# The FFN up-projection GEMM in layer 1: paired high/low activation layout, a wide moving operand over two PSUM banks, and its evacuation

A Trainium2 kernel in Tile, reviewed for correctness before it was run.

## The reference

~~~python
import math
import jax, jax.numpy as jnp
from jax import lax
import numpy as np
D_MODEL = 1024
BATCH = 1
SEQ = 256
DEPTH = 2
N_MIXERS = 2
N_HEADS = 8
HEAD_DIM = D_MODEL // N_HEADS
ATTN_WIDTH = N_HEADS * HEAD_DIM
BLOCK = 256
TOPK_BLOCKS = 3
QUERY_CHUNK = 32
CONV_WIDTH = 3
D_FF = int(math.ceil((8 * D_MODEL / 3) / 256) * 256)
N_ATTN_LAYERS = (DEPTH + 1) // 2
N_CONV_LAYERS = DEPTH // 2
EPS = 1e-6
kernel_name = "hybrid_moba_shortconv_adaln"
def rms_norm(x, gain):
    xf = x.astype(jnp.float32)
    y = xf * lax.rsqrt(jnp.mean(xf * xf, axis=-1, keepdims=True) + EPS)
    return (y * gain.astype(jnp.float32)).astype(x.dtype)
def modulate(x, gain, shift, scale):
    return rms_norm(x, gain) * (1 + scale[:, None, :]) + shift[:, None, :]
def moba_attention(h, w_qkv, w_o, q_gain, k_gain):
    B, S, _ = h.shape
    qkv = (h @ w_qkv).reshape(B, S, 3, N_HEADS, HEAD_DIM).transpose(2, 0, 3, 1, 4)
    q = rms_norm(qkv[0], q_gain) * (HEAD_DIM ** -0.5)
    k = rms_norm(qkv[1], k_gain)
    v = qkv[2]
    n_blocks = -(-S // BLOCK)
    pad = n_blocks * BLOCK - S
    kp = jnp.pad(k, ((0, 0), (0, 0), (0, pad), (0, 0)))
    vp = jnp.pad(v, ((0, 0), (0, 0), (0, pad), (0, 0)))
    k_blocks = kp.reshape(B, N_HEADS, n_blocks, BLOCK, HEAD_DIM)
    v_blocks = vp.reshape(B, N_HEADS, n_blocks, BLOCK, HEAD_DIM)
    k_mean = jnp.mean(k_blocks.astype(jnp.float32), axis=3).astype(k.dtype)
    n_sel = min(TOPK_BLOCKS, n_blocks)
    bi = jnp.arange(B)[:, None, None, None]
    hi = jnp.arange(N_HEADS)[None, :, None, None]
    blk_ids = jnp.arange(n_blocks)
    def chunk(ci):
        q0 = ci * QUERY_CHUNK
        nb = q0 // BLOCK
        qc = lax.dynamic_slice_in_dim(q, q0, QUERY_CHUNK, axis=2)
        k_own = lax.dynamic_slice_in_dim(kp, nb * BLOCK, BLOCK, axis=2)
        v_own = lax.dynamic_slice_in_dim(vp, nb * BLOCK, BLOCK, axis=2)
        route = jnp.einsum('bhqd,bhnd->bhqn', qc, k_mean).astype(jnp.float32)
        route = jnp.where(blk_ids < nb, route, -jnp.inf)
        _, idx = lax.top_k(route, n_sel)
        k_sel = k_blocks[bi, hi, idx]
        v_sel = v_blocks[bi, hi, idx]
        qpos = q0 + jnp.arange(QUERY_CHUNK)
        kpos = nb * BLOCK + jnp.arange(BLOCK)
        s_own = jnp.einsum('bhqd,bhkd->bhqk', qc, k_own).astype(jnp.float32)
        s_own = jnp.where(kpos[None, :] <= qpos[:, None], s_own, -jnp.inf)
        s_sel = jnp.einsum('bhqd,bhqjkd->bhqjk', qc, k_sel).astype(jnp.float32)
        slot_ok = jnp.arange(n_sel) < nb
        s_sel = jnp.where(slot_ok[:, None], s_sel, -jnp.inf)
        s_sel = s_sel.reshape(B, N_HEADS, QUERY_CHUNK, n_sel * BLOCK)
        p = jax.nn.softmax(jnp.concatenate([s_own, s_sel], axis=-1), axis=-1).astype(v.dtype)
        p_own = p[..., :BLOCK]
        p_sel = p[..., BLOCK:].reshape(B, N_HEADS, QUERY_CHUNK, n_sel, BLOCK)
        return (jnp.einsum('bhqk,bhkd->bhqd', p_own, v_own)
                + jnp.einsum('bhqjk,bhqjkd->bhqd', p_sel, v_sel))
    o = lax.map(chunk, jnp.arange(S // QUERY_CHUNK))
    o = o.transpose(1, 0, 3, 2, 4).reshape(B, S, ATTN_WIDTH)
    return o @ w_o
def short_conv(h, w_in, conv_w, w_out):
    S = h.shape[1]
    b_gate, c_gate, u = jnp.split(h @ w_in, 3, axis=-1)
    u = c_gate * u
    up = jnp.pad(u, ((0, 0), (CONV_WIDTH - 1, 0), (0, 0)))
    y = sum(conv_w[j] * up[:, j:j + S] for j in range(CONV_WIDTH))
    return (b_gate * y) @ w_out
def swiglu(h, w_gate_up, w_down):
    g, u = jnp.split(h @ w_gate_up, 2, axis=-1)
    return (jax.nn.silu(g) * u) @ w_down
def setup_inputs(seed: int = 0) -> dict:
    key = jax.random.key(seed)
    ks = jax.random.split(key, 16)
    f32 = jnp.float32
    nrm = lambda k, shape, s: (jax.random.normal(k, shape, f32) * s)
    return {
        "x": nrm(ks[0], (BATCH, SEQ, D_MODEL), 1.0),
        "c": nrm(ks[1], (BATCH, D_MODEL), 1.0),
        "w_ada": nrm(ks[2], (DEPTH, D_MODEL, 6 * D_MODEL), 0.5 * D_MODEL ** -0.5),
        "b_ada": nrm(ks[3], (DEPTH, 6 * D_MODEL), 0.02),
        "norm_mix": 1.0 + nrm(ks[4], (DEPTH, D_MODEL), 0.02),
        "norm_ffn": 1.0 + nrm(ks[5], (DEPTH, D_MODEL), 0.02),
        "w_qkv": nrm(ks[6], (N_ATTN_LAYERS, D_MODEL, 3 * ATTN_WIDTH), D_MODEL ** -0.5),
        "w_o": nrm(ks[7], (N_ATTN_LAYERS, ATTN_WIDTH, D_MODEL), ATTN_WIDTH ** -0.5),
        "q_gain": 1.0 + nrm(ks[8], (N_ATTN_LAYERS, HEAD_DIM), 0.02),
        "k_gain": 1.0 + nrm(ks[9], (N_ATTN_LAYERS, HEAD_DIM), 0.02),
        "w_in": nrm(ks[10], (N_CONV_LAYERS, D_MODEL, 3 * D_MODEL), D_MODEL ** -0.5),
        "conv_w": nrm(ks[11], (N_CONV_LAYERS, CONV_WIDTH, D_MODEL), CONV_WIDTH ** -0.5),
        "w_out": nrm(ks[12], (N_CONV_LAYERS, D_MODEL, D_MODEL), D_MODEL ** -0.5),
        "w_gate_up": nrm(ks[13], (DEPTH, D_MODEL, 2 * D_FF), D_MODEL ** -0.5),
        "w_down": nrm(ks[14], (DEPTH, D_FF, D_MODEL), D_FF ** -0.5),
    }
def reference(x, c, w_ada, b_ada, norm_mix, norm_ffn, w_qkv, w_o, q_gain, k_gain,
              w_in, conv_w, w_out, w_gate_up, w_down):
    sc = jax.nn.silu(c)
    for i in range(DEPTH):
        mod = sc @ w_ada[i] + b_ada[i]
        sh_m, sc_m, g_m, sh_f, sc_f, g_f = jnp.split(mod, 6, axis=-1)
        h = modulate(x, norm_mix[i], sh_m, sc_m)
        j = i // N_MIXERS
        if i % N_MIXERS == 0:
            y = moba_attention(h, w_qkv[j], w_o[j], q_gain[j], k_gain[j])
        else:
            y = short_conv(h, w_in[j], conv_w[j], w_out[j])
        x = x + g_m[:, None, :] * y
        h = modulate(x, norm_ffn[i], sh_f, sc_f)
        x = x + g_f[:, None, :] * swiglu(h, w_gate_up[i], w_down[i])
    return x
_drawn_inputs = setup_inputs
def setup_inputs(seed=0):
    import zlib
    import numpy as np
    out = dict(_drawn_inputs(seed))
    spreads = {}
    factors = {'norm_mix': 4.619, 'norm_ffn': 6.491, 'q_gain': 8.0, 'k_gain': 8.0}
    for name, (base, spread) in spreads.items():
        noise = np.random.default_rng([zlib.crc32(name.encode()), seed]).standard_normal(out[name].shape)
        drawn = base * np.exp(spread * noise) if base else spread * noise
        out[name] = __import__('jax').numpy.asarray(drawn.astype(out[name].dtype))
    for name, factor in factors.items():
        out[name] = (out[name] * factor).astype(out[name].dtype)
    return out
~~~

## The kernel before

This version passed the check below.

~~~python
from contextlib import ExitStack
import concourse.bass as bass
import concourse.tile as tile
from concourse import mybir
from concourse._compat import with_exitstack
from concourse.masks import make_identity
F32 = mybir.dt.float32
F32R = mybir.dt.float32r
BF16 = mybir.dt.bfloat16
AF = mybir.ActivationFunctionType
ALU = mybir.AluOpType
AX = mybir.AxisListType
P = 128
S = 256
D = 1024
KD = D // P
H = 8
HD = 128
DEPTH = 2
D_FF = 2816
KF = D_FF // P
CW = 256
EPS = 1e-6
MASKED = -1e30
SH_M, SC_M, G_M, SH_F, SC_F, G_F = range(6)
N_COLS = DEPTH * 48 + 58 + KD
@with_exitstack
def trunk_kernel(ctx: ExitStack, tc: tile.TileContext, out_in, x_t, cols_in, scale_in, shift_in, ada_in, qk_rows, kv_in,
                 o_in, in_in, gu_in, down_in, out_f):
    nc = tc.nc
    const = ctx.enter_context(tc.tile_pool(name="const", bufs=1))
    wpool = ctx.enter_context(tc.tile_pool(name="wpool", bufs=1))
    act = ctx.enter_context(tc.tile_pool(name="act", bufs=1))
    tmp = ctx.enter_context(tc.tile_pool(name="tmp", bufs=2))
    psum = ctx.enter_context(tc.tile_pool(name="psum", bufs=1, space=bass.MemoryType.PSUM))
    def ps_gemm(name):
        return psum.tile([P, 2, CW], F32, tag="gemm", name=name, bufs=4)
    def ps_misc(name):
        return psum.tile([P, 512], F32, tag="misc", name=name, bufs=2)
    def ps_alt2(name):
        return psum.tile([P, 2, CW], F32, tag="alt", name=name, bufs=2)
    def ps_alt(name):
        return psum.tile([P, 512], F32, tag="alt", name=name, bufs=2)
    cols = const.tile([P, N_COLS], F32, name="cols")
    nc.sync.dma_start(cols, cols_in)
    b_cols, v_cols, c_cols = cols[:, :DEPTH * 48], cols[:, DEPTH * 48:N_COLS - KD], cols[:, N_COLS - KD:]
    ident = const.tile([P, P], F32, name="ident")
    make_identity(nc, ident)
    one = const.tile([P, 1], F32, name="one")
    nc.vector.memset(one, 1.0)
    one_b = const.tile([P, 1], BF16, name="one_b")
    nc.vector.memset(one_b, 1.0)
    firsts = const.tile([P, 1], F32, name="firsts")
    nc.vector.memset(firsts, 0.0)
    for g in range(4):
        nc.vector.memset(firsts[32 * g:32 * g + 1], 1.0)
    inv_d = const.tile([P, 1], F32, name="inv_d")
    nc.vector.memset(inv_d, 1.0 / D)
    eps = const.tile([P, 1], F32, name="eps")
    nc.vector.memset(eps, EPS)
    causal = const.tile([P, P], F32, name="causal")
    nc.gpsimd.memset(causal, 0.0)
    nc.gpsimd.affine_select(out=causal, in_=causal, pattern=[[-1, P]], compare_op=ALU.is_ge, fill=MASKED, base=0,
                            channel_multiplier=1)
    mask_r = const.tile([P, P], F32R, name="mask_r")
    ident_r = const.tile([P, P], F32R, name="ident_r")
    sc = const.tile([P, KD], F32, name="sc")
    def load(src, n, name):
        wf = wpool.tile([P, 8, CW], F32, tag="wf", name=name, bufs=5)
        flat = wf.rearrange("p k c -> p (k c)")[:, :n]
        nc.sync.dma_start(flat, src)
        return flat
    def prep(src, nk, name, early=False):
        wf = load(src, nk * CW, "wf_" + name).rearrange("p (k c) -> p k c", c=CW)
        wh = wpool.tile([P, 8, CW], F32R, tag="wh", name="wh_" + name, bufs=3)
        wl = wpool.tile([P, 8, CW], F32R, tag="wl", name="wl_" + name, bufs=3)
        half = nk // 2
        for a, b in ((0, half), (half, nk)):
            with tc.high_priority(400 if early and a == 0 else 0):
                nc.scalar.activation(wh[:, a:b], wf[:, a:b], AF.Copy)
                nc.vector.tensor_sub(wl[:, a:b], wf[:, a:b], wh[:, a:b].bitcast(F32))
        return wh, wl
    mod = const.tile([P, DEPTH * 48], F32, name="mod")
    c_all = const.tile([P, D], F32, name="c_all")
    def ada_sum(dst, w, name):
        t = tmp.tile([P, D], F32, tag="prod", name="prod_" + name, bufs=1)
        nc.vector.scalar_tensor_tensor(t, w, 1.0, c_all, op0=ALU.mult, op1=ALU.mult, accum_out=dst)
    def ada_piece(l, part, i):
        w = load(ada_in[l, part, i], 2 * D, f"wa_{l}_{part}_{i}").rearrange("p (n d) -> p n d", d=D)
        for n in range(2):
            ada_sum(mcol(l, part, 2 * i + n), w[:, n], f"{l}_{part}_{i}_{n}")
        if i == 3:
            m = mod[:, l * 48 + part * KD:][:, :KD]
            nc.vector.tensor_add(m, m, b_cols[:, l * 48 + part * KD:][:, :KD])
            if part in (SC_M, SC_F):
                g = v_cols[:, (0 if part == SC_M else 16) + l * KD:][:, :KD]
                nc.vector.scalar_tensor_tensor(m, m, 1.0, g, op0=ALU.add, op1=ALU.mult)
    def mcol(l, part, k):
        i = l * 48 + part * KD + k
        return mod[:, i:i + 1]
    def ada_first(m):
        return tuple(wpool.tile([P, 8, CW], F32, tag="wf", name=f"wa0_{t}{m}", bufs=5)
                     .rearrange("p k c -> p (k c)").rearrange("p (n d) -> p n d", n=2) for t in ("sh", "sc"))
    def load_first(tiles, src, k):
        nc.sync.dma_start(tiles[:, k % 2], src[k])
    def first_rows(k):
        wf = wpool.tile([P, 8, CW], F32, tag="wf", name=f"wf_qk_{k}", bufs=5)
        flat = wf.rearrange("p k c -> p (k c)")
        n = D if k else D // 2
        for cs in (slice(0, n), slice(n, D + D // 2)):
            nc.sync.dma_start(flat[:, cs], qk_rows[k][:, cs])
        return wf
    def room(tag, n, name, dtype=F32):
        size = {"al": KF * S + 16, "ah": KF * S, "zh": KD * (S + 32), "zl": KD * (S + 2)}.get(tag, KD * S)
        return act.tile([P, size], dtype, tag=tag, name=name)[:, 16 if tag == "al" else 0:][:, :n]
    def pair_rows(flat):
        return flat.rearrange("p (k s) -> p k s", s=S)
    def new_pair(tag, name, nk):
        return tuple(pair_rows(room(tag + p, nk * S, name + p, F32R)) for p in "hl")
    room("al", 1, "first_al")
    xT = act.tile([P, KD, S], F32, name="xT")
    hs = new_pair("h", "m0", KD)
    room("ah", 1, "first_ah")
    x_tok = room("zh", 2 * D, "x_tok").rearrange("p (t d) -> p t d", d=D)
    for t in range(2):
        nc.sync.dma_start(x_tok[:, t], x_t[:, t])
    shifts, scales = ada_first(0)
    load_first(scales, scale_in, 0)
    load_first(shifts, shift_in, 0)
    wf = first_rows(0)
    qg = const.tile([P, 1], F32, name="qg")
    kg = v_cols[:, 57:58]
    def conv_col(j, k):
        return v_cols[:, 32 + j * KD + k:][:, :1]
    chunks = []
    def add(key, src, nk=KD):
        chunks.append(("w", key, src, nk))
    def ada(l, part):
        return [("a", l, part, i) for i in range(4)]
    def mix(adas, ws, skip=0):
        done = 0
        for i, w in enumerate(ws):
            chunks.append(w)
            want = (len(adas) * max(i + 1 - skip, 0)) // (len(ws) - skip)
            chunks.extend(adas[done:want])
            done = want
    def w(key, src, nk=KD):
        return ("w", key, src, nk)
    qkv = []
    for n, t in ((1, "k"), (2, "v")):
        for j in range(2 if t == "k" else 0, 4):
            qkv.append(w((t, j), kv_in[n * 4 + j - 6]))
    qkv += [w(("o", j), o_in[j]) for j in range(4)]
    adas = ada(0, G_M) + ada(0, SC_F) + ada(0, SH_F)
    for i, ch in enumerate(qkv):
        chunks.append(ch)
        chunks.extend(a for a, at in zip(adas, (2, 2, 2, 2, 4, 4, 4, 4, 7, 7, 8, 8)) if at == i)
    def ffn_chunks(l):
        gu, dn = [], []
        for j in range(KF // 2):
            gu.append(w(("g", l, j), gu_in[l, j]))
            gu.append(w(("u", l, j), gu_in[l, KF // 2 + j]))
        for j in range(4):
            for i, (a, n) in enumerate(((0, 8), (8, 8), (16, 6))):
                dn.append(w(("d", l, j, i), down_in[l, j][:, a * CW:(a + n) * CW], n))
        return gu, dn
    gu, dn = ffn_chunks(0)
    mix(ada(0, G_F) + ada(1, SH_M) + ada(1, SC_M), gu, 4)
    mix(ada(1, G_M) + ada(1, SC_F), dn)
    cin = []
    for j in range(4):
        for n, t in ((1, "cg"), (2, "cu"), (0, "cb")):
            cin.append(w((t, j), in_in[n * 4 + j]))
    late = dict(zip((6, 8, 10, 12), ada(1, SH_F)))
    for i, ch in enumerate(cin + [w(("co", j), out_in[j]) for j in range(4)]):
        chunks.append(ch)
        if i in late:
            chunks.append(late[i])
    gu, dn = ffn_chunks(1)
    mix(ada(1, G_F), gu, 4)
    mix([], dn)
    ready = {}
    pos = [0]
    order = [i for i, ch in enumerate(chunks) if ch[0] == "w"]
    place = {chunks[i][1]: n for n, i in enumerate(order)}
    AHEAD = 2
    first_two = [(t, l, 0) for t in "gu" for l in range(2)] + [("cg", 0), ("cu", 0)]
    def produce(upto):
        while pos[0] < len(chunks) and pos[0] <= upto:
            ch = chunks[pos[0]]
            if ch[0] == "a":
                ada_piece(*ch[1:])
            else:
                ready[ch[1]] = prep(ch[2], ch[3], "_".join(map(str, ch[1])), ch[1] in first_two)
            pos[0] += 1
    def get(key):
        n = place[key]
        produce(order[min(n + AHEAD, len(order) - 1)])
        return ready.pop(key)
    def mm3(ps, lhs, rhs, first, last, cut=0):
        (ah, al), (bh, bl) = lhs, rhs
        nc.tensor.matmul(ps, ah, bh, start=first, stop=False, skip_group_check=True)
        nc.tensor.matmul(ps, ah, bl, start=False, stop=False, skip_group_check=True)
        for a, b in ((0, cut), (cut, S)) if cut else ((0, None),):
            nc.tensor.matmul(ps[:, a:b], al, bh[:, a:b], start=False, stop=last, skip_group_check=True)
    def feat_gemm(parts, xs, nk, cuts=()):
        cuts = list(cuts)
        xh, xl = xs
        for k in range(nk):
            for ps, (wh, wl) in parts:
                for o in range(2):
                    cs = slice(o * P, (o + 1) * P)
                    mm3(ps[:, o], (wh[:, k, cs], wl[:, k, cs]), (xh[:, k], xl[:, k]),
                        k == 0 and o == 0, k == nk - 1, cuts.pop(0) if o and k % 2 and cuts else 0)
    def tok_gemm(parts, xs, nk, between={}):
        xh, xl = xs
        for k in range(nk):
            for fn, *args in between.get(k, ()):
                fn(*args)
            for ps, (wh, wl) in parts:
                for t in range(2):
                    ts = slice(t * P, (t + 1) * P)
                    mm3(ps[:, t], (xh[:, k, ts], xl[:, k, ts]), (wh[:, k], wl[:, k]),
                        k == 0 and t == 0, k == nk - 1)
    RAW = KD * (S + 2)
    def wide_pair(name):
        flat = [room("z" + p, RAW, name + p, F32R) for p in "hl"]
        return (tuple(f[:, :KD * S].rearrange("p (k s) -> p k s", s=S) for f in flat),
                tuple(f.rearrange("p (k s) -> p k s", s=S + 2) for f in flat))
    def raw_in(pair):
        flat = [t.rearrange("p k s -> p (k s)") for t in pair]
        return tuple(f[:, KF * S - RAW:].rearrange("p (k s) -> p k s", s=S + 2) for f in flat)
    def rstd_rows(r, name):
        ps = ps_misc(name)
        for t in range(2):
            nc.tensor.transpose(ps[:, t * P:(t + 1) * P], r[:, t:t + 1].to_broadcast([P, P]), ident)
        return ps[:, :S]
    def modulated_tile(hs, l, sh, scl, rows, k, name):
        t = tmp.tile([P, S], F32, tag="t", name="t_" + name, bufs=3)
        nc.vector.scalar_tensor_tensor(t, xT[:, k], mcol(l, scl, k), rows, op0=ALU.mult, op1=ALU.mult)
        nc.scalar.activation(hs[0][:, k], t, AF.Identity, bias=mcol(l, sh, k))
        nc.vector.scalar_tensor_tensor(hs[1][:, k], t, mcol(l, sh, k), hs[0][:, k].bitcast(F32),
                                       op0=ALU.add, op1=ALU.subtract)
    def modulated(l, sh, scl, rows, name):
        hs = new_pair("h", name, KD)
        for k in range(KD):
            modulated_tile(hs, l, sh, scl, rows, k, f"{name}_{k}")
        return hs
    class Norm:
        def __init__(self, name, l, sh, scl, raw):
            self.name, self.n, self.l, self.sh, self.scl, self.raw = name, 0, l, sh, scl, raw
        def square(self, k):
            sq = tmp.tile([P, S], F32, tag="sq", name=f"sq_{self.name}_{k}", bufs=2)
            nc.scalar.activation(sq, xT[:, k], AF.Square)
            if self.n == 0:
                self.sum = sq
            elif self.n == 1:
                s = tmp.tile([P, S], F32, tag="ssum", name=f"ss_{self.name}_{k}", bufs=1)
                nc.vector.tensor_add(s, self.sum, sq)
                self.sum = s
            else:
                nc.vector.tensor_add(self.sum, self.sum, sq)
            self.n += 1
        def operand(self, k):
            rh, rl = self.raw
            a = mcol(self.l, self.scl, k)
            nc.scalar.activation(rh[:, k, :S], xT[:, k], AF.Copy, scale=a)
            nc.vector.scalar_tensor_tensor(rl[:, k, :S], xT[:, k], a, rh[:, k, :S].bitcast(F32), op0=ALU.mult,
                                           op1=ALU.subtract)
            if k == (4 if self.sh == SH_F else 0):
                i = self.l * 48 + self.sh * KD
                sh = mod[:, i:i + KD].unsqueeze(2).to_broadcast([P, KD, 2])
                nc.scalar.activation(rh[:, :, S:], sh, AF.Copy)
                nc.vector.tensor_sub(rl[:, :, S:], sh, rh[:, :, S:].bitcast(F32))
        def rstd(self):
            ps = ps_misc("ms_" + self.name)
            for t in range(2):
                ts = slice(t * P, (t + 1) * P)
                nc.tensor.matmul(ps[:, t:t + 1], self.sum[:, ts], inv_d, start=True, stop=True)
            sd = tmp.tile([P, 2], F32, tag="sd", name="sd_" + self.name)
            r = tmp.tile([P, 2], F32, tag="rs", name="rs_" + self.name)
            with tc.high_priority(400):
                nc.scalar.activation(sd, ps[:, :2], AF.Sqrt, bias=eps)
                nc.vector.reciprocal(r, sd)
            self.r = r
        def rows(self):
            rows = tmp.tile([P, S], F32, tag="rrow", name="rrow_" + self.name, bufs=1)
            rr = rstd_rows(self.r, "rr_" + self.name)
            with tc.high_priority(400):
                nc.scalar.activation(rows, rr, AF.Copy)
            return rows
    def residual(ps, l, gate, k):
        nc.vector.scalar_tensor_tensor(xT[:, k], ps, mcol(l, gate, k), xT[:, k], op0=ALU.mult, op1=ALU.add)
    def out_proj(keys, xs, l, gate, done, between={}):
        groups = [[0, 1], [2], [3]] if len(keys[0]) == 1 else [[j] for j in range(4)]
        for js in groups:
            pss = {(j, o): psum.tile([P, S], F32, tag="gemm", name=f"op_{keys[j][0][0][0]}_{l}_{j}_{o}", bufs=4)
                   for j in js for o in range(2)}
            base = 0
            total = sum(nk for _, nk in keys[0])
            for i, (_, nk) in enumerate(keys[0]):
                ws = {j: get(keys[j][i][0]) for j in js}
                tiles = [(j, o, k) for j in js for o in range(2) for k in range(nk)]
                if js[0] == 0:
                    tiles.sort(key=lambda t: t[2])
                last = None
                for j, o, k in tiles:
                    if js[0] == 0 and k != last:
                        last = k
                        for fn, *args in between.get(k, ()):
                            fn(*args)
                    wh, wl = ws[j]
                    cs = slice(o * P, (o + 1) * P)
                    mm3(pss[j, o], (wh[:, k, cs], wl[:, k, cs]), (xs[0][:, base + k], xs[1][:, base + k]),
                        base + k == 0, base + k == total - 1)
                base += nk
            with tc.high_priority(400):
                ks = [[2 * j + o] for j, o in pss]
                ks = [sum(ks, [])] if js[0] == 3 else ks
                pss = {2 * j + o: ps for (j, o), ps in pss.items()}
                for group in ks:
                    for k in group:
                        residual(pss[k], l, gate, k)
                    for fn in done:
                        for k in group:
                            fn(k)
    def split(dst, k, src, name, psum_src=False):
        nc.scalar.activation(dst[0][:, k], src, AF.Copy)
        nc.vector.tensor_sub(dst[1][:, k], src, dst[0][:, k].bitcast(F32))
    def settle(name):
        ps = ps_misc("settle_" + name)
        for i in range(2):
            nc.tensor.matmul(ps[:, i:i + 1], one_b.to_broadcast([P, P]), one_b, start=True, stop=True, skip_group_check=True)
    def raw_gemm(keys, norm, name):
        raw = norm.raw
        pss = [[psum.tile([P, S + 2], F32, tag=tag, name=f"raw_{name}_{i}{o}", bufs=n) for o in range(2)]
               for i, (tag, n) in enumerate((("gemm", 4), ("alt", 2)))]
        ws = [get(k) for k in keys]
        for k in range(KD):
            if k == 3:
                norm.rstd()
            if k == 4:
                rows = norm.rows()
                with tc.high_priority(400):
                    hs = modulated(norm.l, norm.sh, norm.scl, rows, name)
            for ps, (wh, wl) in zip(pss, ws):
                for o in range(2):
                    cs = slice(o * P, (o + 1) * P)
                    mm3(ps[o], (wh[:, k, cs], wl[:, k, cs]), (raw[0][:, k], raw[1][:, k]), k == 0, k == KD - 1)
        settle(name)
        res = []
        for i, tag in enumerate("sa"):
            y = tmp.tile([P, 2, S], F32, tag=tag, name=f"rawy_{name}_{i}")
            b = tmp.tile([P, 2], F32, tag="rawb", name=f"rawb_{name}_{i}")
            for o in range(2):
                nc.vector.tensor_copy(b[:, o:o + 1], pss[i][o][:, S:S + 1])
                nc.vector.tensor_mul(y[:, o], pss[i][o][:, :S], rows)
            res.append((y, b))
        return res[0], res[1], hs
    def ffn(l, norm, av, done):
        for j in range(KF // 2):
            if j == 0:
                (s, bs), (a, ba), hs = raw_gemm([("g", l, j), ("u", l, j)], norm, f"f{l}")
                for o in range(2):
                    nc.scalar.activation(s[:, o], s[:, o], AF.Silu, bias=bs[:, o:o + 1])
                    nc.vector.scalar_tensor_tensor(a[:, o], a[:, o], ba[:, o:o + 1], s[:, o], op0=ALU.add,
                                                   op1=ALU.mult)
            else:
                pg, pu = ps_gemm(f"pg_{l}_{j}"), ps_gemm(f"pu_{l}_{j}")
                feat_gemm([(pg, get(("g", l, j)))], hs, KD, (128, 64, 192, 96) if (l, j) == (0, 1) else ())
                feat_gemm([(pu, get(("u", l, j)))], hs, KD)
                s = tmp.tile([P, 2, S], F32, tag="s", name=f"s_{l}_{j}")
                nc.scalar.activation(s, pg, AF.Silu)
                a = tmp.tile([P, 2, S], F32, tag="a", name=f"a_{l}_{j}")
                nc.vector.tensor_mul(a, s, pu)
            split(av, slice(2 * j, 2 * j + 2), a, f"{l}_{j}")
        out_proj([[(("d", l, j, i), n) for i, n in enumerate((8, 8, 6))] for j in range(4)], av, l, G_F, done)
    def mod_sums(w, name):
        n = w.shape[1]
        ps = ps_misc("mod_ps_" + name)[:, :n * P]
        for k in range(KD):
            g = 32 * (k % 4)
            nc.tensor.matmul(ps[g:g + 32].rearrange("p (n c) -> p n c", c=P), sc[:, k:k + 1].to_broadcast([P, 32]),
                             w[:, :, k * P:(k + 1) * P], start=k < 4, stop=k >= 4, skip_group_check=True,
                             tile_position=(0, g))
        y = tmp.tile([P, 2 * P], F32, tag="t", name="mod_y_" + name, bufs=3)[:, :n * P]
        nc.scalar.activation(y, ps, AF.Copy)
        return y
    def mod_columns(y, name):
        ps = ps_misc(f"mod_c_{name}")
        n = y.shape[1] // P
        for i in range(n):
            nc.tensor.matmul(ps[:, i:i + 1], y[:, i * P:(i + 1) * P], firsts, start=True, stop=True)
        return ps[:, :n]
    def shift_columns(y, k):
        ps = mod_columns(y, f"sh{k}")
        for n in range(ps.shape[1]):
            nc.scalar.activation(mcol(0, SH_M, k + n), ps[:, n:n + 1], AF.Identity,
                                 bias=b_cols[:, SH_M * KD + k + n:][:, :1])
    def scale_of(m, k, sums):
        nc.vector.scalar_tensor_tensor(m, sums, b_one[:, k:k + 1], v_cols[:, k:k + 1], op0=ALU.add, op1=ALU.mult)
    def scale_column(w, k):
        m = mcol(0, SC_M, k)
        ada_sum(m, w, f"sc{k}")
        scale_of(m, k, m)
    def normed(k):
        t = tmp.tile([P, S], F32, tag="t", name=f"t_m0_{k}", bufs=3)
        nc.vector.scalar_tensor_tensor(t, xT[:, k], mcol(0, SC_M, k), rows0, op0=ALU.mult, op1=ALU.mult)
        return t
    def h_operand(k, t):
        nc.scalar.activation(hs[0][:, k], t, AF.Identity, bias=mcol(0, SH_M, k))
        nc.vector.scalar_tensor_tensor(hs[1][:, k], t, mcol(0, SH_M, k), hs[0][:, k].bitcast(F32),
                                       op0=ALU.add, op1=ALU.subtract)
    def w_part(wf, ops, a, b):
        wh, wl = ops
        nc.scalar.activation(wh[:, a:b], wf[:, a:b], AF.Copy)
        nc.vector.tensor_sub(wl[:, a:b], wf[:, a:b], wh[:, a:b].bitcast(F32))
    def w_operands(k, wf):
        ops = (wpool.tile([P, 8, CW], F32R, tag="wh", name=f"wh_qk_{k}", bufs=3),
               wpool.tile([P, 8, CW], F32R, tag="wl", name=f"wl_qk_{k}", bufs=3))
        w_part(wf, ops, 0, 2)
        return ops
    def operands(k, t, wf, ops):
        h_operand(k, t)
        w_part(wf, ops, 2, 4)
        w_part(wf, ops, 4, 6)
    def first_products(k, ops, js):
        wh, wl = ops
        for j in js:
            for t in range(2):
                ts = slice(t * P, (t + 1) * P)
                if j < 4:
                    lhs, rhs = (wh[:, j, ts], wl[:, j, ts]), (hs[0][:, k], hs[1][:, k])
                else:
                    lhs, rhs = (hs[0][:, k, ts], hs[1][:, k, ts]), (wh[:, j], wl[:, j])
                mm3(accs[j][:, t], lhs, rhs, k == 0 and t == 0, k == KD - 1)
    accs = [ps_gemm(f"pq_{j}") for j in range(4)] + [ps_alt2(f"pk_{j}") for j in range(2)]
    def keep_warm(n):
        ps = ps_misc("warm")
        for _ in range(n):
            nc.tensor.matmul(ps[:, :2 * P].rearrange("p (n c) -> p n c", c=P), ident_r,
                             ident_r.unsqueeze(1).to_broadcast([P, 2, P]), start=True, stop=True, skip_group_check=True)
    def turn_x(i, room):
        ps = room(f"xT_{i}").rearrange("p (k s) -> p k s", s=S)
        for k in range(2):
            for t in range(2):
                nc.tensor.transpose(ps[:, k, t * P:(t + 1) * P], x_tok[:, t, (2 * i + k) * P:][:, :P], ident)
        return ps
    with tc.manual_schedule(engines={mybir.EngineType.PE, mybir.EngineType.DVE, mybir.EngineType.Activation}):
        nc.vector.tensor_copy(ident_r, ident)
        nc.vector.tensor_copy(mask_r, causal)
        std = const.tile([P, 2], F32, name="std0")
        nc.scalar.activation(std[:, :1], eps, AF.Silu)
        keep_warm(4)
        nc.scalar.activation(sc, c_cols, AF.Silu)
        nc.scalar.activation(std[:, :1], eps, AF.Sqrt)
        b_one = const.tile([P, KD], F32, name="b_one")
        nc.vector.tensor_scalar(b_one, b_cols[:, SC_M * KD:][:, :KD], 1.0, None, op0=ALU.add)
        nc.vector.tensor_scalar(qg, v_cols[:, 56:57], HD ** -0.5, None, op0=ALU.mult)
        c_ps = [ps_alt(f"c_ps_{i}") for i in range(2)]
        for k in range(KD):
            nc.tensor.matmul(c_ps[k // 4][:, k % 4 * P:][:, :P], sc[:, k:k + 1].to_broadcast([P, P]), ident, start=True,
                             stop=True)
        keep_warm(6)
        sq = room("zl", RAW, "sq0")
        ssq = const.tile([P, 2], F32, name="ssq0")
        nc.scalar.activation(sq[:, :D], x_tok[:, 0], AF.Square, accum_out=ssq[:, 0:1])
        nc.vector.scalar_tensor_tensor(sq[:, D:2 * D], x_tok[:, 1], 1.0, x_tok[:, 1], op0=ALU.mult, op1=ALU.mult,
                                       accum_out=ssq[:, 1:2])
        for i in range(2):
            nc.scalar.activation(c_all[:, i * 512:(i + 1) * 512], c_ps[i], AF.Copy)
        nc.scalar.activation(std, ssq, AF.Sqrt, bias=eps, scale=1.0 / D)
        rstd0 = const.tile([P, 2], F32, name="rstd0")
        nc.vector.reciprocal(rstd0, std)
        x_ps = turn_x(0, ps_alt)
        nc.vector.tensor_copy(xT[:, 0:2], x_ps)
        y = mod_sums(scales[:, 0:1], "sc0")
        rr0 = rstd_rows(rstd0, "rr_0")
        rows0 = tmp.tile([P, S], F32, tag="rrow", name="rows0", bufs=1)
        nc.scalar.activation(rows0, rr0, AF.Copy)
        ps = mod_columns(y, "sc0")
        scale_of(mcol(0, SC_M, 0), 0, ps)
        y = mod_sums(shifts[:, 0:1], "sh0")
        x_ps = turn_x(1, ps_alt)
        t = normed(0)
        nc.vector.tensor_copy(xT[:, 2:4], x_ps)
        ops = w_operands(0, wf)
        shift_columns(y, 0)
        x_ps = [turn_x(i, ps_alt) for i in (2, 3)]
        operands(0, t, wf, ops)
        for i in range(2):
            nc.scalar.activation(xT[:, 4 + 2 * i:6 + 2 * i], x_ps[i], AF.Copy)
        for k in range(KD):
            n = k + 1
            if n < KD:
                if n % 2 == 0:
                    shifts, scales = ada_first(n // 2)
                    load_first(shifts, shift_in, n)
                    load_first(shifts, shift_in, n + 1)
                elif n == 1:
                    load_first(shifts, shift_in, 1)
                load_first(scales, scale_in, n)
                wf = first_rows(n)
            ja, jb = ((2, 3), (1, 2), (1, 4), (0, 3))[min(k, 3)]
            sums = n < KD and (n == 1 or n % 2 == 0)
            first_products(k, ops, range(0, ja))
            if sums:
                y = mod_sums(shifts[:, 1:2] if n == 1 else shifts, f"sh{n}")
            if n < KD:
                scale_column(scales[:, n % 2], n)
            first_products(k, ops, range(ja, jb))
            if n < KD:
                ops_n = w_operands(n, wf)
                if sums:
                    shift_columns(y, n)
                t = normed(n)
            first_products(k, ops, range(jb, 6))
            if n < KD:
                operands(n, t, wf, ops_n)
                ops = ops_n
    qT = room("ah", 2 * H * S, "qkT").rearrange("p (a h s) -> p a h s", a=2, h=H)
    vp = room("al", 2 * D + H * 3 * P, "vp")
    v_sb = vp[:, :2 * D].rearrange("p (t d) -> p t d", d=D)
    probs = vp[:, 2 * D:].rearrange("p (h s) -> p h s", s=3 * P)
    rq = const.tile([P, 2, 2, 4], F32, name="rq")
    def tok_rstd(dst, src, name):
        ss = tmp.tile([P, 4], F32, tag="ss", name="ss_" + name)
        for t in range(2):
            for h in range(2):
                sq = tmp.tile([P, HD], F32, tag="sqh", name=f"sqh_{name}_{t}{h}")
                nc.scalar.activation(sq, src[:, t, h * HD:(h + 1) * HD], AF.Square,
                                     accum_out=ss[:, 2 * t + h:2 * t + h + 1])
        sd = tmp.tile([P, 4], F32, tag="sd4", name="sd_" + name)
        nc.scalar.activation(sd, ss, AF.Sqrt, bias=eps, scale=1.0 / HD)
        nc.vector.reciprocal(dst, sd)
    turned, prob = {}, {}
    q_sq = {}
    def q_features(j, src):
        q_sq[j] = tmp.tile([P, 2, CW], F32, tag="s", name=f"qsq_{j}")
        nc.scalar.activation(q_sq[j], src, AF.Square)
        nc.vector.tensor_scalar(qT[:, 0, 2 * j:2 * j + 2], src, qg, None, op0=ALU.mult)
    def q_sums(ps, a):
        for g in range(4):
            nc.tensor.matmul(ps[32 * g:32 * g + 32, a], one.to_broadcast([P, 32]), q_sq[2 * a + g // 2][:, g % 2],
                             start=True, stop=True, skip_group_check=True, tile_position=(0, 32 * g))
    def q_rstd(src):
        y = tmp.tile([P, 2, S], F32, tag="s", name="q_y")
        nc.scalar.activation(y, src, AF.Copy)
        ps = ps_misc("q_cols")
        for a in range(2):
            for t in range(2):
                nc.tensor.transpose(ps[:, (2 * a + t) * P:][:, :P], y[:, a, t * P:(t + 1) * P], ident)
        sd = tmp.tile([P, 2, 2, 4], F32, tag="sdq", name="sd_q", bufs=1)
        nc.scalar.activation(sd, ps.rearrange("p (a t g r) -> p a t g r", a=2, t=2, r=32)[:, :, :, :, 0], AF.Sqrt,
                             bias=eps, scale=1.0 / HD)
        nc.vector.reciprocal(rq, sd)
    def to_features(j, src):
        tk = tmp.tile([P, 2, CW], F32, tag="s", name=f"tk_{j}")
        rk = tmp.tile([P, 4], F32, tag="rk", name=f"rk_{j}")
        tok_rstd(rk, src, f"{j}")
        for t in range(2):
            for h in range(2):
                cs = slice(h * HD, (h + 1) * HD)
                nc.scalar.activation(tk[:, t, cs], src[:, t, cs], AF.Copy, scale=rk[:, 2 * t + h:2 * t + h + 1])
        turned[j] = tk
    def turn(j):
        tk = turned.pop(j)
        pt = ps_misc(f"pt_{j}")
        for h in range(2):
            for t in range(2):
                nc.tensor.transpose(pt[:, h * S + t * P:][:, :P], tk[:, t, h * HD:(h + 1) * HD], ident)
        nc.scalar.activation(qT[:, 1, 2 * j:2 * j + 2], pt.rearrange("p (h s) -> p h s", s=S), AF.Copy, scale=kg)
    def softmax(h):
        q, k = qT[:, 0, h], qT[:, 1, h]
        ps = ps_alt(f"s_{h}")
        nc.tensor.matmul(ps[:, 0:P], q[:, 0:P], k[:, 0:P], start=True, stop=False, skip_group_check=True)
        nc.tensor.matmul(ps[:, P:3 * P], q[:, P:S], k, start=False, stop=False, skip_group_check=True)
        nc.tensor.matmul(ps.rearrange("p (t q) -> p t q", t=2)[:, :, :P], ident_r,
                         mask_r.unsqueeze(1).to_broadcast([P, 2, P]), start=False, stop=True, skip_group_check=True)
        mx = tmp.tile([P, 2], F32, tag="mx", name=f"mx_{h}")
        nb = tmp.tile([P, 2], F32, tag="nb", name=f"nb_{h}")
        sums = tmp.tile([P, 2], F32, tag="sums", name=f"sums_{h}")
        rs = tmp.tile([P, 2], F32, tag="rsm", name=f"rsm_{h}")
        pr = tmp.tile([P, 3 * P], F32, tag="a", name=f"pr_{h}")
        spans = (slice(0, P), slice(P, 3 * P))
        for t, sp in enumerate(spans):
            nc.vector.reduce_max(mx[:, t:t + 1], ps[:, sp], axis=AX.X)
        r = rq[:, h // 4, :, h % 4]
        nc.vector.scalar_tensor_tensor(nb, mx, -1.0, r, op0=ALU.mult, op1=ALU.mult)
        for t, sp in enumerate(spans):
            nc.scalar.activation(pr[:, sp], ps[:, sp], AF.Exp, bias=nb[:, t:t + 1], scale=r[:, t:t + 1],
                                 accum_out=sums[:, t:t + 1])
        nc.vector.reciprocal(rs, sums)
        for t, sp in enumerate(spans):
            nc.scalar.activation(pr[:, sp], pr[:, sp], AF.Copy, scale=rs[:, t:t + 1])
        prob[h] = pr
    def turn_probs(h):
        pr = prob.pop(h)
        pt = ps_misc(f"prt_{h}")
        for i in range(3):
            nc.tensor.transpose(pt[:, i * P:(i + 1) * P], pr[:, i * P:(i + 1) * P], ident)
        nc.scalar.activation(probs[:, h], pt[:, :3 * P], AF.Copy)
    ov, _ = wide_pair("ov")
    def mix_values(h):
        po = ps_misc(f"po_{h}")
        cs = slice(h * HD, (h + 1) * HD)
        nc.tensor.matmul(po[:, :S], v_sb[:, 0, cs], probs[:, h, :S], start=True, stop=False)
        nc.tensor.matmul(po[:, P:S], v_sb[:, 1, cs], probs[:, h, S:], start=False, stop=True)
        split(ov, h, po[:, :S], f"o{h}")
    ahead = get(("k", 2))
    for j in range(3):
        q_features(j, accs[j])
    q_ps = ps_misc("q_sums").rearrange("p (a s) -> p a s", s=S)
    q_sums(q_ps, 0)
    q_features(3, accs[3])
    q_sums(q_ps, 1)
    q_rstd(q_ps)
    for j in range(2):
        to_features(j, accs[4 + j])
    plan = {}
    points = [[2, 2], [2, 6], [3, 2], [3, 6], [4, 2], [4, 6], [5, 2], [5, 5], [6, 0], [6, 3], [6, 5]]
    plan[0, 4] = [(turn, 0)]
    for i, at in enumerate(points):
        plan[tuple(at)] = [(fn, n) for fn, n, ok in ((mix_values, i - 3, 0 <= i - 3), (turn_probs, i - 2, 0 <= i - 2 < 8),
                                                     (turn, i + 1, i < 3), (softmax, i, i < 8)) if ok]
    def between(g):
        return {k: plan[g, k] for k in range(KD) if (g, k) in plan}
    for j in range(2, 4):
        pk = ps_gemm(f"pk_{j}")
        tok_gemm([(pk, ahead if j == 2 else get(("k", j)))], hs, KD, between(j - 2))
        to_features(j, pk)
    for j in range(4):
        pv = ps_gemm(f"pv_{j}")
        tok_gemm([(pv, get(("v", j)))], hs, KD, between(2 + j))
        nc.scalar.activation(v_sb[:, :, j * CW:(j + 1) * CW], pv, AF.Copy)
    av = new_pair("a", "a0", KF)
    n0 = Norm("n0", 0, SH_F, SC_F, raw_in(av))
    out_proj([[(("o", j), KD)] for j in range(4)], ov, 0, G_M, (n0.square, n0.operand), between(6))
    zv, zraw = wide_pair("zv")
    n1 = Norm("n1", 1, SH_M, SC_M, zraw)
    ffn(0, n0, av, (n1.square, n1.operand))
    ups = [act.tile([P, 2, S + 2], F32, tag=f"up{i}", name=f"up{i}") for i in range(2)]
    for u in ups:
        nc.vector.memset(u[:, :, 0:2], 0.0)
    for j in range(4):
        up = ups[j % 2]
        if j == 0:
            (cg, bc), (cu, bu), hs = raw_gemm([("cg", j), ("cu", j)], n1, "m1")
            for o in range(2):
                nc.scalar.activation(cg[:, o], cg[:, o], AF.Identity, bias=bc[:, o:o + 1])
                nc.vector.scalar_tensor_tensor(up[:, o, 2:], cu[:, o], bu[:, o:o + 1], cg[:, o], op0=ALU.add,
                                               op1=ALU.mult)
        else:
            pc, pu = ps_gemm(f"pc_{j}"), ps_gemm(f"pu_{j}")
            feat_gemm([(pc, get(("cg", j)))], hs, KD)
            feat_gemm([(pu, get(("cu", j)))], hs, KD)
            cg = tmp.tile([P, 2, S], F32, tag="s", name=f"cg_{j}")
            nc.scalar.activation(cg, pc, AF.Copy)
            with tc.high_priority(400):
                nc.vector.tensor_mul(up[:, :, 2:], cg, pu)
        pb = (ps_alt2 if j else ps_gemm)(f"pb_{j}")
        feat_gemm([(pb, get(("cb", j)))], hs, KD, () if j else (128, 64, 192, 96))
        y = tmp.tile([P, 2, S], F32, tag="a", name=f"y_{j}")
        with tc.high_priority(400):
            for o in range(2):
                k = 2 * j + o
                nc.scalar.activation(y[:, o], up[:, o, 0:S], AF.Copy, scale=conv_col(0, k))
            for i in (1, 2):
                for o in range(2):
                    nc.vector.scalar_tensor_tensor(y[:, o], up[:, o, i:i + S], conv_col(i, 2 * j + o), y[:, o],
                                                   op0=ALU.mult, op1=ALU.add)
        z = tmp.tile([P, 2, S], F32, tag="s", name=f"z_{j}")
        with tc.high_priority(400):
            nc.vector.tensor_mul(z, y, pb)
            split(zv, slice(2 * j, 2 * j + 2), z, f"z{j}")
    av = new_pair("a", "a1", KF)
    n2 = Norm("n2", 1, SH_F, SC_F, raw_in(av))
    out_proj([[(("co", j), KD)] for j in range(4)], zv, 1, G_M, (n2.square, n2.operand))
    def store(k):
        if k >= KD - 2:
            nc.sync.dma_start(out_f[:, k], xT[:, k])
        elif k % 2:
            nc.sync.dma_start(out_f[:, k - 1:k + 1], xT[:, k - 1:k + 1])
    ffn(1, n2, av, (store,))
def _lay_out(inputs):
    import numpy as np
    a = {k: np.asarray(v) for k, v in inputs.items()}
    def feats(v):
        return v.reshape(-1, P).T
    def chunks(w):
        k, j = w.shape[0] // P, w.shape[1] // CW
        return w.reshape(k, P, j, CW).transpose(2, 1, 0, 3).reshape(j, P, k * CW)
    ada = a["w_ada"].reshape(DEPTH, D, 6, KD, P)
    turned = ada.transpose(0, 2, 3, 4, 1)
    qkv = a["w_qkv"][0]
    def sums(part):
        return ada[0, :, part].reshape(KD, P, KD, P).transpose(2, 1, 0, 3).reshape(KD, P, D)
    return {
        "out": chunks(a["w_out"][0]),
        "x_tok": a["x"][0].reshape(2, P, D).transpose(1, 0, 2),
        "cols": np.concatenate([feats(a[n]) for n in ("b_ada", "norm_mix", "norm_ffn", "conv_w", "q_gain", "k_gain", "c")],
                               axis=1),
        "scale": np.concatenate([sums(SC_M)[:1], turned[0, SC_M, 1:]]),
        "shift": sums(SH_M),
        "ada": turned.reshape(DEPTH, 6, 4, 2, P, D).transpose(0, 1, 2, 4, 3, 5).reshape(DEPTH, 6, 4, P, 2 * D),
        "qk_rows": qkv[:, :D + D // 2].reshape(KD, P, D + D // 2),
        "kv": chunks(qkv[:, D + D // 2:]),
        "o": chunks(a["w_o"][0]),
        "in": chunks(a["w_in"][0]),
        "gate_up": np.stack([chunks(w) for w in a["w_gate_up"]]),
        "down": np.stack([chunks(w) for w in a["w_down"]]),
    }
def kernel(**inputs):
    import numpy as _np
    import concourse.bacc as _bacc
    import concourse.tile as _tile
    from concourse import mybir as _mybir
    from concourse.bass_utils import run_bass_kernel_spmd as _run
    nc = _bacc.Bacc("TRN2", target_bir_lowering=False, num_devices=1)
    arrays, args = {}, []
    for name, a in _lay_out(inputs).items():
        a = _np.ascontiguousarray(a)
        arrays[f"in_{name}_dram"] = a
        args.append(nc.dram_tensor(f"in_{name}_dram", a.shape, _mybir.dt.from_np(a.dtype), kind="ExternalInput").ap())
    args.append(nc.dram_tensor("out_0_dram", (P, KD, S), _mybir.dt.from_np(_np.dtype("float32")),
                               kind="ExternalOutput").ap())
    with _tile.TileContext(nc) as tc:
        trunk_kernel(tc, *args)
    r = _run(nc, [arrays], core_ids=[0])
    return _np.ascontiguousarray(r.results[0]["out_0_dram"].transpose(2, 1, 0).reshape(1, S, D))
~~~

## The change

The high and low float32r parts of the modulated activations move into one tile, `hp`, laid out `[P, KD, 2, S]`, so that both parts of a feature tile are adjacent. For the odd chunks of layer 1's up projection, one 512-column matmul multiplies the high weights by both parts at once. A 256-column matmul adds the low weights times the high part. The two halves of each PSUM bank are summed on evacuation, which replaces three matmuls per tile with two.

~~~diff
--- before.py
+++ after.py
@@ -118,9 +118,10 @@
     def new_pair(tag, name, nk):
         return tuple(pair_rows(room(tag + p, nk * S, name + p, F32R)) for p in "hl")
     room("al", 1, "first_al")
     xT = act.tile([P, KD, S], F32, name="xT")
-    hs = new_pair("h", "m0", KD)
+    hp = act.tile([P, KD, 2, S], F32R, name="hp")
+    hs = hp[:, :, 0], hp[:, :, 1]
     room("ah", 1, "first_ah")
     x_tok = room("zh", 2 * D, "x_tok").rearrange("p (t d) -> p t d", d=D)
     for t in range(2):
         nc.sync.dma_start(x_tok[:, t], x_t[:, t])
@@ -211,8 +212,21 @@
                 for o in range(2):
                     cs = slice(o * P, (o + 1) * P)
                     mm3(ps[:, o], (wh[:, k, cs], wl[:, k, cs]), (xh[:, k], xl[:, k]),
                         k == 0 and o == 0, k == nk - 1, cuts.pop(0) if o and k % 2 and cuts else 0)
+    def feat_gemm2(pss, w, nk, low_first):
+        wh, wl = w
+        for k in range(nk):
+            for o in range(2):
+                cs = slice(o * P, (o + 1) * P)
+                ps = pss[o].rearrange("p (a s) -> p a s", s=S)
+                for low in (low_first, not low_first):
+                    if low:
+                        nc.tensor.matmul(ps[:, 0], wl[:, k, cs], hp[:, k, 0], start=k == 0 and low_first,
+                                         stop=k == nk - 1 and not low_first, skip_group_check=True)
+                    else:
+                        nc.tensor.matmul(ps, wh[:, k, cs], hp[:, k], start=k == 0 and not low_first,
+                                         stop=k == nk - 1 and low_first, skip_group_check=True)
     def tok_gemm(parts, xs, nk, between={}):
         xh, xl = xs
         for k in range(nk):
             for fn, *args in between.get(k, ()):
@@ -241,9 +255,8 @@
         nc.scalar.activation(hs[0][:, k], t, AF.Identity, bias=mcol(l, sh, k))
         nc.vector.scalar_tensor_tensor(hs[1][:, k], t, mcol(l, sh, k), hs[0][:, k].bitcast(F32),
                                        op0=ALU.add, op1=ALU.subtract)
     def modulated(l, sh, scl, rows, name):
-        hs = new_pair("h", name, KD)
         for k in range(KD):
             modulated_tile(hs, l, sh, scl, rows, k, f"{name}_{k}")
         return hs
     class Norm:
@@ -365,15 +378,27 @@
                     nc.scalar.activation(s[:, o], s[:, o], AF.Silu, bias=bs[:, o:o + 1])
                     nc.vector.scalar_tensor_tensor(a[:, o], a[:, o], ba[:, o:o + 1], s[:, o], op0=ALU.add,
                                                    op1=ALU.mult)
             else:
-                pg, pu = ps_gemm(f"pg_{l}_{j}"), ps_gemm(f"pu_{l}_{j}")
+                split_up = l == 1 and j % 2
+                pg, pu = ps_gemm(f"pg_{l}_{j}"), None if split_up else ps_gemm(f"pu_{l}_{j}")
                 feat_gemm([(pg, get(("g", l, j)))], hs, KD, (128, 64, 192, 96) if (l, j) == (0, 1) else ())
-                feat_gemm([(pu, get(("u", l, j)))], hs, KD)
+                if split_up:
+                    pus = [ps_alt(f"pu_{l}_{j}_{o}") for o in range(2)]
+                    feat_gemm2(pus, get(("u", l, j)), KD, j % 4 == 1)
+                else:
+                    feat_gemm([(pu, get(("u", l, j)))], hs, KD)
                 s = tmp.tile([P, 2, S], F32, tag="s", name=f"s_{l}_{j}")
                 nc.scalar.activation(s, pg, AF.Silu)
                 a = tmp.tile([P, 2, S], F32, tag="a", name=f"a_{l}_{j}")
-                nc.vector.tensor_mul(a, s, pu)
+                if split_up:
+                    for o in range(2):
+                        b = tmp.tile([P, S], F32, tag="t", name=f"pub_{l}_{j}_{o}", bufs=3)
+                        nc.scalar.activation(b, pus[o][:, S:], AF.Copy)
+                        nc.vector.tensor_add(b, b, pus[o][:, :S])
+                        nc.vector.tensor_mul(a[:, o], s[:, o], b)
+                else:
+                    nc.vector.tensor_mul(a, s, pu)
             split(av, slice(2 * j, 2 * j + 2), a, f"{l}_{j}")
         out_proj([[(("d", l, j, i), n) for i, n in enumerate((8, 8, 6))] for j in range(4)], av, l, G_F, done)
     def mod_sums(w, name):
         n = w.shape[1]
~~~

## The check

The check is the build for the chip, then a run in the instruction-level simulator with its race detector on. The run must end, and the outputs must be finite and agree with the reference within bounds. The ways it can end:

A. it passes
B. a data race: two accesses to the same memory (SBUF, PSUM or DRAM) that nothing orders, a PSUM bank conflict among them
C. a semaphore race: a wait that different increments can meet, or an increment or clear that is not ordered with a wait and can change what the wait sees
D. deadlock or hang: instructions wait on each other for ever, whether the build finds the cycle, the simulator stops, or the run times out
E. NaN or inf turns up in an output or on the way
F. wrong values: finite, but they differ from the reference by more than the check allows
G. a read of memory that was never written or still holds another tile's data, or an access out of bounds
H. the build refuses the kernel: no space, an operand or instruction that the hardware rules do not allow, or a check of the builder such as low-precision accumulation
I. the chip stops the program with an error

## The review, before the run

**PSUM bits in `feat_gemm2` (least trusted place).** Each `o` has its own `ps_alt` tile of 512 fp32, exactly one bank. Columns 0–255 collect wh·hh + wl·hh, and columns 256–511 collect wh·hl.
- For j = 3, 7 the wide matmul goes first with `start=k == 0 and not low_first`. It covers the whole bank, and everything after it accumulates.
- For j = 1, 5, 9 the 256-column low matmul carries the start. The wide matmul that follows, with start False, meets set bits in columns 0–255 and clear bits in 256–511. It must add in one half and overwrite in the other within a single instruction.
- The Trainium skill's PSUM page says that a start clears the bits of the whole 2 KiB bank on the quadrants written, and that a later matmul decides per column. That gives the right result, and stale data in the upper half is replaced.
- The old `feat_gemm` already relies on half of this: only `o == 0` starts, and `ps[:, 1]` opens on cleared bits. The mixed case in one instruction is new.

**Stop flags.** For j = 3, 7 the last stop covers only `ps[:, 0]`, so columns 256–511 never see a stop. `softmax` already reads columns P:2P, which its final stopping matmul does not cover. All these calls set `skip_group_check=True`. Safe.

**Operand rules.** `hp[:, k]` is `[P, 2, S]`, 512 contiguous float32r elements, and the output view is also `[P, 2, S]`. The skill's TensorE page allows 512 moving columns for every dtype. Both operands are F32R. Safe.

**One `hp` instead of a fresh pair per phase.** Writers are `h_operand` and `modulated_tile`; readers are the GEMMs and, for the high part, the `scalar_tensor_tensor` in those same two functions.
- Each slice such as `hs[0][:, k]` is a separate contiguous 1 KiB run, so high and low do not overlap.
- Rewrites for f0, m1 and f1 are ordered against earlier matmul reads by Tile's tracking inside one tile. Formerly the single-slot release did this.
- `modulated` now reads the enclosing `hs`. The later rebinding through `raw_gemm` returns the same tuple. Safe.
- No code slices `hs` over a range of k, so the new stride between k rows is harmless.

**Space.** The old pair took 2 × 8 KiB per partition; `hp` takes 8·2·256·4 = 16 KiB. PSUM stays at 4 gemm + 2 misc + 2 alt = 8 banks.

**Slots of `alt`.** In layer 1, `raw_gemm` takes both slots at j = 0 and its `y` and `b` copies release them. The `pus` tiles of j = 1, 3, 5, 7, 9 then take both in turn, freed by the activation and the add. No reader waits on a later chunk, and nothing else uses `alt` during this ffn. No cycle.

**Slots of `t`.** `b` uses tag "t" with `bufs=3` and the same `[P, S]` F32 shape. The eight `modulated_tile` uses come first, and j = 1 depends on them anyway. Two `b` tiles per chunk fit.

**Evacuation.** ACT copies `pus[o][:, S:]` to `b`. DVE then adds `pus[o][:, :S]`, with only one PSUM input. The add needs `b`, so ACT and DVE do not read that bank together. While ACT works on o = 1, DVE may be on o = 0, which is another bank. The multiply into `a[:, o]` precedes `split`. Safe.

**Python details.** `None if split_up else ps_gemm(...)` binds to the second tuple element only. `pu` is never used when it is None. Weights are still fetched g then u, so `get` and `AHEAD` see the same order.

**Numerics.** The three products match `mm3`; only the fp32 summation order differs.

Chances: A 90%, B 1.5%, C 0.5%, D 2%, E 1%, F 2%, G 1%, H 1.5%, I 0.5%.

Forecast: A

## The result

The version passed the check. It also gave the right result on a Trainium2 chip.

## An earlier try

An earlier version of this change was refused by the build:

~~~text
AssertionError: Matmult output 0 (pu_1_1_5297): the access pattern [[512, 128], [0, 2], [1, 256]] ([step, count] pairs, steps in elements) names some elements more than once. No semaphore wait can go between two writes of one instruction, and bass does not define which of them stays (an accumulating DMA loses additions). Name each element once, or split the instruction into several, each waiting for the one before to complete.
  line 740, in kernel: trunk_kernel(tc, *args)
  line 696, in trunk_kernel: ffn(1, n2, av, (store,))
  line 381, in ffn: feat_gemm2([(pu, get(("u", l, j)))], KD)
  line 223, in feat_gemm2: nc.tensor.matmul(ps[:, o].unsqueeze(1).to_broadcast([P, 2, S]), wh[:, k, cs], hp[:, k],
~~~

From that version to this one:

~~~diff
--- before.py
+++ after.py
@@ -213,15 +213,19 @@
                     cs = slice(o * P, (o + 1) * P)
                     mm3(ps[:, o], (wh[:, k, cs], wl[:, k, cs]), (xh[:, k], xl[:, k]),
                         k == 0 and o == 0, k == nk - 1, cuts.pop(0) if o and k % 2 and cuts else 0)
-    def feat_gemm2(parts, nk):
+    def feat_gemm2(pss, w, nk, low_first):
+        wh, wl = w
         for k in range(nk):
-            for ps, (wh, wl) in parts:
-                for o in range(2):
-                    cs = slice(o * P, (o + 1) * P)
-                    nc.tensor.matmul(ps[:, o], wl[:, k, cs], hp[:, k, 0], start=k == 0 and o == 0, stop=False,
-                                     skip_group_check=True)
-                    nc.tensor.matmul(ps[:, o].unsqueeze(1).to_broadcast([P, 2, S]), wh[:, k, cs], hp[:, k],
-                                     start=False, stop=k == nk - 1, skip_group_check=True)
+            for o in range(2):
+                cs = slice(o * P, (o + 1) * P)
+                ps = pss[o].rearrange("p (a s) -> p a s", s=S)
+                for low in (low_first, not low_first):
+                    if low:
+                        nc.tensor.matmul(ps[:, 0], wl[:, k, cs], hp[:, k, 0], start=k == 0 and low_first,
+                                         stop=k == nk - 1 and not low_first, skip_group_check=True)
+                    else:
+                        nc.tensor.matmul(ps, wh[:, k, cs], hp[:, k], start=k == 0 and not low_first,
+                                         stop=k == nk - 1 and low_first, skip_group_check=True)
     def tok_gemm(parts, xs, nk, between={}):
         xh, xl = xs
         for k in range(nk):
@@ -375,16 +379,25 @@
                     nc.vector.scalar_tensor_tensor(a[:, o], a[:, o], ba[:, o:o + 1], s[:, o], op0=ALU.add,
                                                    op1=ALU.mult)
             else:
-                pg, pu = ps_gemm(f"pg_{l}_{j}"), ps_gemm(f"pu_{l}_{j}")
+                split_up = l == 1 and j % 2
+                pg, pu = ps_gemm(f"pg_{l}_{j}"), None if split_up else ps_gemm(f"pu_{l}_{j}")
                 feat_gemm([(pg, get(("g", l, j)))], hs, KD, (128, 64, 192, 96) if (l, j) == (0, 1) else ())
-                if l == 1 and j % 2:
-                    feat_gemm2([(pu, get(("u", l, j)))], KD)
+                if split_up:
+                    pus = [ps_alt(f"pu_{l}_{j}_{o}") for o in range(2)]
+                    feat_gemm2(pus, get(("u", l, j)), KD, j % 4 == 1)
                 else:
                     feat_gemm([(pu, get(("u", l, j)))], hs, KD)
                 s = tmp.tile([P, 2, S], F32, tag="s", name=f"s_{l}_{j}")
                 nc.scalar.activation(s, pg, AF.Silu)
                 a = tmp.tile([P, 2, S], F32, tag="a", name=f"a_{l}_{j}")
-                nc.vector.tensor_mul(a, s, pu)
+                if split_up:
+                    for o in range(2):
+                        b = tmp.tile([P, S], F32, tag="t", name=f"pub_{l}_{j}_{o}", bufs=3)
+                        nc.scalar.activation(b, pus[o][:, S:], AF.Copy)
+                        nc.vector.tensor_add(b, b, pus[o][:, :S])
+                        nc.vector.tensor_mul(a[:, o], s[:, o], b)
+                else:
+                    nc.vector.tensor_mul(a, s, pu)
             split(av, slice(2 * j, 2 * j + 2), a, f"{l}_{j}")
         out_proj([[(("d", l, j, i), n) for i, n in enumerate((8, 8, 6))] for j in range(4)], av, l, G_F, done)
     def mod_sums(w, name):
~~~

## Why

**The output pattern.** The earlier try wrote the wide product through `ps[:, o].unsqueeze(1).to_broadcast([P, 2, S])`. Both S-column halves were thus addressed to the same 256 columns. The build refused it: the pattern has the pair `[0, 2]`, so the instruction "names some elements more than once".

This version takes a full-bank tile per `o` and views it as `ps = pss[o].rearrange("p (a s) -> p a s", s=S)`. The steps are 256 and 1, so all 512 columns are named once. The two halves are added later by an instruction instead of inside the matmul. Between the two tries, this is the change that removes what the build named.

**The bits.** Every `pus[o]` tile fills one bank, so a start for `o = 0` cannot clear the group of `o = 1`. Each tile gets exactly one start, on whichever matmul is first at `k == 0`.
- For j = 3 and 7 that is the wide one. It writes all 512 columns, and the low one adds to columns 0–255.
- For j = 1, 5 and 9 it is the low one. It clears the bank's bits and sets those of columns 0–255. The wide matmul then adds on 0–255 and overwrites on 256–511. Old contents of the upper half cannot leak in.

The outputs agreed with the reference, and both orders occur in the one run.

Two slips would have hurt (not run). A start on the wide matmul too, when `low_first` holds, would overwrite the `k == 0` low product. No start at all would let the j = 3 tile add onto what an earlier chunk left where bits are set.

**The evacuation.** `nc.scalar.activation(b, pus[o][:, S:], AF.Copy)` must finish before `nc.vector.tensor_add(b, b, pus[o][:, :S])`, because the add reads `b`. So ACT and DVE never read that bank at once. The add has a single PSUM operand. By the Trainium skill's PSUM page, a Vector instruction given two PSUM tensor inputs reads the second as zeros, so adding the halves directly would have dropped whichever half was the second input on the chip (not run).

**The shared `hp`.** Each `hs[0][:, k]` or `hs[1][:, k]` is its own run of 256 elements. `modulated_tile` rewrites them for f0, m1 and f1 after the earlier phase's GEMMs in code order, and Tile tracks the overlap inside one tile. The race detector reported nothing. Both parts lie in one tile so that the single access pattern `hp[:, k]` can name all 512 moving columns; before, they were two tiles.

**Slots.** The `alt` tag has two slots. In layer 1, `raw_gemm` holds them at j = 0, and its copies and multiplies release them. Each odd chunk then takes both, released by its own activations and adds, which precede the next odd chunk in code order. PSUM stays at 4 + 2 + 2 banks.

**Numbers.** The products are still wh·hh, wh·hl and wl·hh. Only the order of the fp32 additions moves.

**Not settled.** The build stopped the earlier try at its first refused matmul, so that version was never run. The error margin is not shown. No run isolates `low_first` true from false, so a need for the alternation is neither shown nor denied.

## On a chip

A simulator pass alone leaves open whether silicon also adds in one half of a bank and overwrites in the other within a single matmul. Here the reported Trainium2 run gave the right result, and these matmuls write all 128 partitions, so partly written quadrants do not come into it. This rests on that result and the code; how many chip runs were made is not shown.

## The review in hindsight

The forecast of A was right. The deciding step was the bit trace for j = 1, 5, 9: the wide matmul "must add in one half and overwrite in the other within a single instruction", closed by the per-column rule and the single start per bank. The evacuation step was also sound, since the add's need for `b` keeps ACT and DVE apart in one bank.

There is one real gap. Under "Operand rules" the review checked width, dtype and shape of the output view, but did not say that its steps name every column once. That is exactly the rule on which the earlier try was refused. Here the `rearrange` line makes it plain, so the conclusion did not suffer.

## What to carry to other kernels

When one matmul is widened to do the work of two, write out its output pattern as step and count pairs: a step of 0 with a count above 1 on the output is refused at build, so partial sums made by one instruction need columns of their own and an explicit add, and sums into the same columns need separate matmuls. Then trace start flags per bank and 32-partition quadrant, column by column, for each issue order, and confirm that, where products accumulate, exactly one start reaches each of them, ahead of the other matmuls that accumulate there. For the added evacuation, check that the accesses of different engines to one bank are ordered and that a Vector instruction has at most one PSUM tensor input.
